# A change to a kernel

A Trainium2 kernel in raw Bass. Each change is traced through the code before it is run; then its result is given, and at the end why.

## The inputs

From the reference program:

~~~python
D_MODEL = 1024
BATCH = 1
SEQ = 512
DEPTH = 2
HEAD_DIM = 128
RET_HEADS = D_MODEL // (2 * HEAD_DIM)
RET_DK = HEAD_DIM
RET_DV = HEAD_DIM
HGRN_HEADS = D_MODEL // (2 * HEAD_DIM)
HGRN_DK = HEAD_DIM
HGRN_DV = HEAD_DIM
RET_WIDTH = RET_HEADS * RET_DV
HGRN_WIDTH = HGRN_HEADS * HGRN_DV
MIX_WIDTH = RET_WIDTH + HGRN_WIDTH
RET_QK_W = RET_HEADS * RET_DK
HGRN_QK_W = HGRN_HEADS * HGRN_DK
SPLIT_SIZES = (RET_QK_W, RET_QK_W, RET_WIDTH, RET_WIDTH,
               HGRN_QK_W, HGRN_QK_W, HGRN_WIDTH, HGRN_WIDTH)
IN_COLS = sum(SPLIT_SIZES)
D_FF = 2816
CONV_WIDTH = 3
CHUNK = 64
ROPE_BASE = 10000.0
EPS = 1e-6
N_MOD = 6
PLE_DIM = 256
HEAD_DIM_2 = 64
N_Q_HEADS = 16
N_KV_HEADS = 4
Q_PER_KV = N_Q_HEADS // N_KV_HEADS
WINDOW = 128
BLOCK = 128
ROPE_THETA = 10000.0
ATT_Q = N_Q_HEADS * HEAD_DIM_2
ATT_KV = N_KV_HEADS * HEAD_DIM_2
RW_HEADS = 16
RW_HEAD = 64
RW_DIM = RW_HEADS * RW_HEAD
DECAY_RANK = 64
ICLR_RANK = 64
GATE_RANK = 160
FFN_DIM = 2816
CONV_W = 3
def setup_inputs(seed=0):
    out = dict(first_inputs(seed))
    for name, value in second_inputs(seed + 1).items():
        if name != "x":
            out[name + "_2"] = value
    return out
def setup_inputs(seed=0):
    import zlib
    import numpy as np
    out = dict(_drawn_inputs(seed))
    spreads = {}
    factors = {'ret_norm_w': 6.259,
     'hgrn_norm_w': 5.295,
     'hgrn_lb_logits': 8.0,
     'norm2_w': 2.92,
     'conv_b': 8.0,
     'att_sinks_2': 4.739,
     'rw_gn_b_2': 4.947,
     'conv_b_2': 4.929}
    for name, (base, spread) in spreads.items():
        noise = np.random.default_rng([zlib.crc32(name.encode()), seed]).standard_normal(out[name].shape)
        drawn = base * np.exp(spread * noise) if base else spread * noise
        out[name] = __import__('jax').numpy.asarray(drawn.astype(out[name].dtype))
    for name, factor in factors.items():
        out[name] = (out[name] * factor).astype(out[name].dtype)
    return out
~~~

## The kernel

This version passes the check below. Parts that the changes do not touch are left out, as marked.

~~~python
from contextlib import ExitStack
import numpy as np
import concourse.bass as bass
from concourse import mybir
F32 = mybir.dt.float32
F32R = mybir.dt.float32r
I32 = mybir.dt.int32
ALU = mybir.AluOpType
ACT = mybir.ActivationFunctionType
AX = mybir.AxisListType
P = 128
D = 1024
S = 512
KD = D // P
DEPTH = 2
EPS = 1e-6
GN_EPS = 64e-5
FF = 2816
KF = FF // P
class Steps:
    def __init__(self, eng, own):
        self.eng, self.own, self.count, self.last = eng, own, 0, None
    def do(self, ins, signal=None):
        if signal is None:
            self.count += 1
            signal = (self.own, self.count)
        ins.then_inc(signal[0], 1)
        self.last = signal
        return signal
    def settle(self):
        if self.last is not None:
            self.eng.wait_ge(*self.last)
class Stage:
    def __init__(self, run, ctx, tag):
        self.run, self.nc, self.ctx, self.tag, self.sems = run, run.nc, ctx, tag, []
# ... lines 36 to 40 left out
    def sb(self, name, shape, dt=F32):
        return self.ctx.enter_context(self.nc.sbuf_tensor(f"{self.tag}_{name}", shape, dt))
# ... lines 43 to 62 left out
class Ring:
    COLS, FLAGS = 4096, 8
    def __init__(self, sc):
        self.hi, self.lo = sc.sb("w_hi", [P, self.COLS], F32R), sc.sb("w_lo", [P, self.COLS], F32R)
        self.hi_in = [sc.sem(f"w_hi_in{i}") for i in range(self.FLAGS)]
        self.lo_in = [sc.sem(f"w_lo_in{i}") for i in range(self.FLAGS)]
        self.neg_made, self.used = sc.sem("w_neg_made"), sc.sem("w_used")
        self.pieces, self.at, self.negated = [], 0, 0
    def append(self, src, width, flush):
# ... lines 72 to 74 left out
        before = sum(p[2] < end for p in self.pieces)
        self.pieces.append((src, width, self.at, before, flush))
        self.at += size
    def span(self, n):
        at, width = self.pieces[n][2] % self.COLS, self.pieces[n][1]
# ... lines 80 to 82 left out
    def load_high(self, pool, n):
        src, _, _, before, _ = self.pieces[n]
        if before:
            pool.wait_ge(self.used, before)
        pool.dma_start(self.hi[:, self.span(n)], src).then_inc(self.hi_in[n % self.FLAGS], 16)
    def add_raw(self, pool, n):
        pool.wait_ge(self.neg_made, n + 1)
        pool.dma_start(self.lo[:, self.span(n)], self.pieces[n][0], accum_op=ALU.add)\
            .then_inc(self.lo_in[n % self.FLAGS], 16)
    def stream(self, pool):
        added = 0
        for n, piece in enumerate(self.pieces):
# ... lines 95 to 98 left out
        while added < len(self.pieces):
            self.add_raw(pool, added)
            added += 1
    def negate(self, st, upto):
        while self.negated <= min(upto, len(self.pieces) - 1):
# ... lines 104 to 109 left out
def halved(units, count):
    out = [(i, src[:, 512 * h:512 * h + 512], 512, False) for h in range(2) for i, (src, _) in enumerate(units[:count])]
    out += [(i + count, src, width, i == 0) for i, (src, width) in enumerate(units[count:])]
# ... lines 113 to 115 left out
class Weights:
    def __init__(self, ring, stream):
        self.ring, self.hi, self.lo, self.base = ring, ring.hi, ring.lo, len(ring.pieces)
        self.widths, self.last = [], {}
        for i, (unit, src, width, flush) in enumerate(stream):
            ring.append(src, width, flush)
            self.widths.append(width)
            self.last[unit] = self.base + i + 1
        self.count = len(stream)
        self.taken = 0
        start = ring.pieces[self.base][2]
        own = [p[2] - start for p in ring.pieces[self.base:]]
        self.early, self.head = sum(at < 3072 for at in own), sum(at < 4096 for at in own)
    def done(self, units):
        return self.ring.used, self.last[units - 1]
    def high(self, st, unit):
# ... lines 132 to 137 stand in the diff
        pe.wait_ge(self.ring.lo_in[n % self.ring.FLAGS], self.ring.landed(n))
        return self.ring.span(n).start
    def blocks(self, pe, out, hh, hl, k0=0, first=True, last=True, ready=None):
        s, ks = self.take(pe), self.widths[self.taken - 1] // P
        for k in range(ks):
# ... lines 143 to 147 left out
            mm = pe.matmul(out, self.lo[:, a], hh[:, k0 + k, :], start=False, stop=last and k == ks - 1)
            if k == ks - 1:
                mm.then_inc(self.ring.used, 1)
            yield k
    def project(self, pe, out, hh, hl, k0=0, first=True, last=True, between=None, ready=None):
        for k in self.blocks(pe, out, hh, hl, k0, first, last, ready):
            if between is not None:
                between(k)
    def project_tokens(self, pe, outs, hh, hl, u, cols, hi_ready=None, lo_ready=None, after=None):
        s = self.take(pe)
        nk = D // cols
        for j in range(nk):
# ... lines 160 to 171 left out
            if j == nk - 1:
                mm.then_inc(self.ring.used, 1)
            if after is not None:
                after(k)
    def project_group(self, pe, outs, hh, hl, edge):
        for h in range(2):
            at = [self.take(pe) for _ in outs]
            for j in range(4):
                k = 4 * h + j
                edge.wait(pe, "hi", k + 1)
# ... lines 182 to 185 left out
                edge.wait(pe, "lo", k + 1)
                for s, out in zip(at, outs):
                    a = slice(s + j * P, s + (j + 1) * P)
                    mm = pe.matmul(out, self.hi[:, a], hl[:, k, :], start=False, stop=k == KD - 1)
                    if j == 3:
                        mm.then_inc(self.ring.used, 1)
class Edge:
    SUMS = {"sq": 8, "acc": 7, "sum": 1, "r": 1}
    TWICE = {"sq": 16, "acc": 14, "sum": 2, "r": 2}
    KINDS = {"first": {**SUMS, "xn": 8, "hi": 8, "h": 8, "lo": 8},
             "plain": {**SUMS, "x": 8, "xn": 8, "hi": 8, "h": 8, "lo": 8},
# ... lines 197 to 199 left out
             "last": {**SUMS, "x": 8},
             "again": {"xn": 8, "hi": 8, "lo": 8}}
    def __init__(self, run, kind):
        self.run, self.sems, self.base = run, run.edge_sems, dict(run.edge_base)
        for name, n in self.KINDS[kind].items():
            run.edge_base[name] += n
    def wait(self, eng, name, n):
        eng.wait_ge(self.sems[name], self.base[name] + n)
    def sig(self, name, n):
        return self.sems[name], self.base[name] + n
    def hi_ready(self, pe):
        return lambda k: self.wait(pe, "hi", k + 1)
    def lo_ready(self, pe):
        return lambda k: self.wait(pe, "lo", k + 1)
    def act_square(self, st, k, src, part=0):
        if k >= 2:
            self.wait(st.eng, "acc", 7 * part + k - 1)
        st.settle()
        st.do(st.eng.activation(self.run.w[:, k % 2, :], src, ACT.Square), self.sig("sq", 8 * part + k + 1))
    def dve_acc(self, st, k, part=0):
        acc, w = self.run.acc, self.run.w[:, k % 2, :]
        self.wait(st.eng, "sq", 8 * part + k + 1)
        st.settle()
        if k == 0:
            ins = st.eng.tensor_copy(acc[:, :], w)
        else:
            ins = st.eng.tensor_tensor(acc[:, :], acc[:, :], w, ALU.add)
        st.do(ins, self.sig("acc", 7 * part + k + 1))
    def pe_sum(self, pe, part=0):
        bank, ones = self.run.banks[6], self.run.ones
        self.wait(pe, "acc", 7 * part + 7)
        pe.matmul(bank[:, :], ones[:, :], self.run.acc[:, :], start=True, stop=False)
# ... lines 232 to 241 stand in the diff
        st.settle()
        st.do(st.eng.activation(run.rstd[:, :], run.rstd[:, :], ACT.Exp, scale=-0.5), self.sig("r", part + 1))
    def dve_norm(self, st):
        run = self.run
        self.wait(st.eng, "r", 1)
        for k in range(KD + 1):
            if k < KD:
                st.settle()
                st.do(st.eng.tensor_tensor(run.w[:, k % 3, :], run.x[:, k, :], run.rstd[:, :], ALU.mult),
                      self.sig("xn", k + 1))
            if k:
                self.wait(st.eng, "h", k)
                st.do(st.eng.tensor_tensor(run.hl[:, k - 1, :], run.w[:, (k - 1) % 3, :],
                                           run.hh[:, k - 1, :].bitcast(F32), ALU.subtract), self.sig("lo", k))
    def act_affine(self, st, k, scale, shift):
        run = self.run
        w = run.w[:, k % 3, :]
        self.wait(st.eng, "xn", k + 1)
        st.do(st.eng.activation(run.hh[:, k, :], w, ACT.Identity, scale=scale[:, k:k + 1], bias=shift[:, k:k + 1]),
              self.sig("hi", k + 1))
        st.settle()
        st.do(st.eng.activation(w, w, ACT.Identity, scale=scale[:, k:k + 1], bias=shift[:, k:k + 1]),
              self.sig("h", k + 1))
    def dve_add(self, st, k, y, gain):
        run = self.run
        if k == 0:
            self.wait(st.eng, "r", 1)
# ... lines 269 to 271 left out
        st.do(st.eng.scalar_tensor_tensor(out=run.x[:, k, :], in0=y, scalar=gain[:, k:k + 1], in1=run.x[:, k, :],
                                          op0=ALU.mult, op1=ALU.add), self.sig("x", k + 1))
    def dve_final(self, st, k, gain):
        run = self.run
        if k == 0:
            self.wait(st.eng, "r", 1)
        st.settle()
        st.do(st.eng.scalar_tensor_tensor(out=run.x[:, k, :], in0=run.x[:, k, :], scalar=gain[:, k:k + 1],
                                          in1=run.rstd[:, :], op0=ALU.mult, op1=ALU.mult), self.sig("x", 8 + k + 1))
    def act_high(self, st, k, scale, after=0):
        run = self.run
        self.wait(st.eng, "x", after + k + 1)
        st.settle()
        st.do(st.eng.activation(run.hh[:, k, :], run.x[:, k, :], ACT.Identity,
                                scale=1.0 if scale is None else scale[:, k:k + 1]), self.sig("hi", k + 1))
    def dve_low(self, st, k, scale):
        run = self.run
        self.wait(st.eng, "hi", k + 1)
        st.settle()
        hh, x = run.hh[:, k, :].bitcast(F32), run.x[:, k, :]
# ... lines 292 to 296 left out
        st.do(ins, self.sig("lo", k + 1))
    def dve_again(self, st, scale):
        run = self.run
        for k in range(KD + 1):
            if k < KD:
                st.settle()
                st.do(st.eng.tensor_tensor(run.w[:, k % 3, :], run.x[:, k, :], run.rstd[:, :], ALU.mult),
                      self.sig("xn", k + 1))
            if k:
                self.wait(st.eng, "hi", k)
                st.settle()
# ... lines 308 to 320 stand in the diff
        self.raw = sc.sb("ada_raw", [P, slots, 2, S]) if raw is None else raw
        self.ROWS, self.rows = rows, sc.sb("ada_rows", [P, rows, S])
        self.loaded = [sc.sem(f"ada_loaded{i}") for i in range(slots)]
        self.added, self.used = sc.sem("ada_added"), sc.sem("ada_used")
        self.steps, self.groups = len(sources), len(sources) // 4
    def load(self, sp, d):
        if d >= self.SLOTS:
            sp.wait_ge(self.added, d - self.SLOTS + 1)
        sp.dma_start(self.raw[:, d % self.SLOTS, :, :], self.src[d]).then_inc(self.loaded[d % self.SLOTS], 16)
    def add(self, st, d):
# ... lines 331 to 333 left out
        if d % 4 == 0 and g >= self.ROWS:
            st.eng.wait_ge(self.used, g - self.ROWS + 1)
        for j in range(2):
            k = 2 * (d % 4) + j
            w = self.raw[:, d % self.SLOTS, j, :]
# ... lines 339 to 345 left out
    def product(self, pe, g):
# ... lines 347 to 350 left out
        mm.then_inc(self.used, 1)
A_COLS = {"norm1": 8, "norm2": 8, "ret_w": 4, "hgrn_w": 4, "lb0": 4, "lb1": 4, "lsel": 1, "ada_b": 48,
          "conv0": KF, "conv1": KF, "conv2": KF, "conv_b": KF}
RW = 1024
B_COLS = {"norm_mix_pre": 8, "mu_r": 8, "mu_k": 8, "mu_v": 8, "mu_wa": 1, "mu_g": 2, "w0": 8, "a0": 8, "k_k": 8,
          "k_a": 8, "r_k": 8, "gn_w": 8, "gn_b": 8, "norm_mix_post": 8, "norm_ffn_pre": 8, "conv0": 2 * KF,
          "conv1": 2 * KF, "conv2": 2 * KF, "conv_b": 2 * KF, "norm_ffn_post": 8, "norm_ple": 8}
# ... lines 358 to 364 left out
B_AT, B_N = offsets(B_COLS)
# ... lines 366 to 370 left out
    hi = np.float32(6.28125)
# ... lines 372 to 392 left out
def prologue(run, io, edge, nxt):
    with ExitStack() as ctx:
# ... lines 395 to 423 left out
        def _(pool):
            edge.wait(pool, "acc", 2)
        @block.scalar
        def _(act):
# ... lines 428 to 430 left out
            act.wait_ge(rope_ready, 1)
            st.do(act.activation(run.b_cos[:, :], turns[:, :], ACT.Sin), (rope_made, 1))
            st.do(act.activation(run.b_sin[:, :], ang[:, :], ACT.Sin), (rope_made, 2))
# ... lines 434 to 439 stand in the diff
        @block.vector
        def _(dve):
            st = Steps(dve, own_v)
            for i, value in enumerate((EPS, 10.0 * float(np.log(2.0)), GN_EPS, 0.5)):
                st.do(dve.memset(run.eps[:, i:i + 1], value))
# ... lines 445 to 453 left out
            for d in range(16):
                ada.add(st, d)
                if d >= 9:
                    edge.dve_acc(st, d - 9)
# ... lines 458 to 460 left out
            dve.wait_ge(ada.used, 4)
# ... lines 462 to 479 left out
def mixer_a(run, io, l, ws, edge, after, nxt):
    with ExitStack() as ctx:
        sc = Stage(run, ctx, f"ma{l}")
        x, banks, mods, par = run.x, run.banks, run.mods, run.par_a[:, l, :]
        hh, hl = run.hh, run.hl
        mh, ml = sc.sb("m_hi", [P, KD, S], F32R), sc.sb("m_lo", [P, KD, S], F32R)
        first_out = 8 + 24
# ... lines 487 to 491 left out
        raw, sw = sc.sb("raw", [P, 2, S]), sc.sb("sw", [P, 2, S])
# ... lines 493 to 502 left out
        eb = run.spare[:, 2:4]
# ... lines 504 to 507 left out
        diff, qk = raw, sw
# ... lines 509 to 514 left out
        p_free = sc.sem("p_free")
        sw_in = [sc.sem("sw_in0"), sc.sem("sw_in1")]
# ... lines 517 to 522 left out
        ez_made, ezc_made, z_made = sc.sem("ez_made"), sc.sem("ezc_made"), sc.sem("z_made")
# ... lines 524 to 549 left out
        def _(act):
# ... lines 551 to 603 left out
            def head_rstd(H):
# ... lines 605 to 608 left out
                st.do(act.activation(orstd[:, :], banks[6][:, :], ACT.Ln, scale=1.0 / P, bias=run.eps[:, 0:1]),
# ... lines 610 to 613 left out
            for k in range(KD):
                edge.act_affine(st, k, run.scale, mods[:, l, 0:8])
                if k == 1:
                    ws.first_pieces(st, ws.head)
# ... lines 618 to 620 left out
            for n in range(8):
                ws.high(st, n + 1)
# ... lines 623 to 628 left out
            for G in range(9):
                J = G - 1
                for u in range(3):
                    i = 3 * G + u
                    if G < 8 or u == 0:
                        ws.high(st, 8 + i + 1)
# ... lines 635 to 662 left out
                    elif G < 4:
# ... lines 664 to 666 left out
                        st.do(act.activation(raw[:, u, :], banks[i % 2][:, :], ACT.Copy), (p_free, i + 1))
                        st.settle()
                        act.dma_start(sw[0:64, u, :], raw[64:128, u, :]).then_inc(sw_in[u], 16)
                        act.dma_start(sw[64:128, u, :], raw[0:64, u, :]).then_inc(sw_in[u], 16)
                    elif u == 0:
# ... lines 672 to 675 left out
                        st.do(act.activation(ez, banks[i % 2][:, :], ACT.Exp, scale=-1.0), (p_free, i + 1))
                    else:
                        silu_parts(i, qin[(G - 4) % 2])
                        if G == 4:
                            exps(0, [1, 2])
# ... lines 681 to 689 stand in the diff
        def _(pe):
            eye, ones = run.eye, run.ones
            six = [0]
# ... lines 693 to 784 left out
            for G in range(8):
                for u in range(3):
                    i = 3 * G + u
                    if i >= 2:
                        pe.wait_ge(p_free, i - 1)
# ... lines 790 to 796 left out
            pe.wait_ge(p_free, 24)
            pe.wait_ge(merged_made, 7)
            early = [ws.blocks(pe, banks[n][:, :], mh, ml) for n in range(2)]
# ... lines 800 to 807 left out
            for n in range(2, KD):
                after.wait(pe, "x", n - 1)
                ws.project(pe, banks[n % 2][:, :], mh, ml)
            pe.wait_ge(*ws.done(first_out + KD))
# ... lines 812 to 869 left out
        def rotate(st, h, u):
            dve, r = st.eng, rot[:, h % 2, u, :]
            dve.wait_ge(sw_in[u], 32 * (h + 1))
# ... lines 873 to 878 left out
        def forget(st, h, i):
            dve = st.eng
            dve.wait_ge(p_free, i + 1)
            st.settle()
            st.do(dve.tensor_scalar(ez, ez, float(np.exp(np.float32(43.0))), None, ALU.min), (ezc_made, h + 1))
        def forget_sums(st, h):
            dve = st.eng
            dve.wait_ge(z_made, h + 1)
# ... lines 887 to 915 left out
        def keep_level(st, h, li):
# ... lines 917 to 921 left out
            if li == 0:
                dve.wait_ge(o_made, HEADS + h)
                own = run.eye[:, :].unsqueeze(1).broadcast_to([P, 4, P])
                ins = dve.tensor_tensor(out, src, own, ALU.mult)
            else:
                own = masks[:, li - 1, :].unsqueeze(1).broadcast_to([P, 4, P])
# ... lines 928 to 945 left out
        def _(dve):
# ... lines 947 to 1018 left out
            if ada:
                dve.wait_ge(ada.used, ada.groups)
                st.settle()
# ... lines 1022 to 1033 stand in the diff
    return halved([(io["a_wgv"][l, n], D) for n in range(2 * KF)] + down_units(io["a_wd"], l), 4)
def ffn_a(run, io, l, ws, edge, after, nxt):
    with ExitStack() as ctx:
        sc = Stage(run, ctx, f"fa{l}")
        x, banks, mods, par = run.x, run.banks, run.mods, run.par_a[:, l, :]
        hh, hl = run.hh, run.hl
        yh = [sc.sb("y_hi0", [P, 2 * KD, S], F32R), sc.sb("y_hi1", [P, KF - 2 * KD, S], F32R)]
        yl0 = sc.sb("y_lo0", [P, 2 * KD, S], F32R)
        with run.nc.sbuf_tensor(f"fa{l}_ada_raw", [P, 3, 2, S], F32) as raw:
            pass
        yl = [yl0, sc.sb("y_lo1", [P, KF - 2 * KD, S], F32R)]
        ada = Ada(sc, run, [io["ada"][1, g, d] for g in range(12) for d in range(4)], 3, raw, 4) if l == 0 else None
# ... lines 1046 to 1064 left out
        def _(act):
            st = Steps(act, own_a)
            edge.act_rstd(st)
            for k in range(KD):
# ... lines 1069 to 1074 stand in the diff
                    ws.high(st, 2 * j + 2)
                    act.wait_ge(*ws.done(2 * j + 1))
                    if j >= 2:
# ... lines 1078 to 1082 left out
                    st.settle()
                    st.do(act.activation(conv[:, (j - 1) % 2, :], conv[:, (j - 1) % 2, :], ACT.Silu,
                                         bias=col("conv_b", j - 1)), (silu_made, j))
# ... lines 1086 to 1092 stand in the diff
            sc.leave(act)
        @block.tensor
        def _(pe):
            ws.project_group(pe, [banks[b][:, :] for b in (0, 2, 1, 3)], hh, hl, edge)
            sc.enter(pe)
            for j in range(2, KF):
# ... lines 1099 to 1105 left out
            for n in range(KD):
                if n >= 2:
                    after.wait(pe, "x", n - 1)
                for part in range(3):
                    ready = (lambda k: pe.wait_ge(lo_made, 2 * KD * (part // 2) + k + 1)) if n == 0 else None
                    ws.project(pe, banks[4 + n % 2][:, :], yh[part // 2], yl[part // 2], k0=KD * (part % 2),
                               first=part == 0, last=part == 2, ready=ready)
            pe.wait_ge(*ws.done(2 * KF + 3 * KD))
            sc.leave(pe)
            after.pe_sum(pe)
        @block.vector
        def _(dve):
# ... lines 1118 to 1125 left out
            for j in range(KF + 1):
                if j < KF:
# ... lines 1128 to 1153 left out
            if ada:
                dve.wait_ge(ada.used, ada.groups)
                st.settle()
# ... lines 1157 to 1169 stand in the diff
    out = []
    for n in range(KD):
        for k0 in range(0, KF, KD):
            k1 = min(k0 + KD, KF)
# ... lines 1174 to 1179 left out
def sigmoid_steps(st, dst, src, signal, half, bias=0.0, free=None):
    act = st.eng
    st.settle()
    st.do(act.activation(dst, src, ACT.Tanh, scale=0.5, bias=bias), free)
    st.settle()
    st.do(act.activation(dst, dst, ACT.Identity, scale=0.5, bias=half), signal)
# ... lines 1186 to 1197 left out
def attention_b(run, io, l, ws, edge, again, nxt, mixed):
    with ExitStack() as ctx:
        sc = Stage(run, ctx, f"at{l}")
        half = run.eps[:, 3:4]
        banks, par = run.banks, run.par_b[:, l, :]
        hh, hl = run.hh, run.hl
        gain = par[:, B_AT["norm_mix_pre"][0]:B_AT["norm_mix_pre"][1]]
        oh, ol = sc.sb("o_hi", [P, KD, S], F32R), sc.sb("o_lo", [P, KD, S], F32R)
        raw, sw, rot = sc.sb("raw", [P, 2, S]), sc.sb("sw", [P, 2, S]), sc.sb("rot", [P, 2, S])
# ... lines 1207 to 1217 left out
        p_free, v_used = sc.sem("p_free"), sc.sem("v_used")
        sw_in = [sc.sem("sw_in0"), sc.sem("sw_in1")]
# ... lines 1220 to 1228 left out
            return banks[(0, 1, 7)[i] if i < 3 else (i - 3) % 2]
        @block.sync
        def _(sp):
# ... lines 1232 to 1237 stand in the diff
            st = Steps(act, own_a)
            def exps(t):
                b = t % 3
# ... lines 1241 to 1266 left out
            nr = 0
            for n in range(20):
                ws.high(st, n + 1)
# ... lines 1270 to 1276 left out
                if n < 12:
                    b = nr % 2
                    if nr >= 2:
# ... lines 1280 to 1289 stand in the diff
                        st.settle()
                        st.do(act.activation(v_scale[:, :], banks[6][:, 0:4], ACT.Copy))
                        for t in range(4):
                            st.settle()
                            st.do(act.activation(v_tok[:, t, :], banks[2 + t][:, 0:256], ACT.Identity,
                                                 scale=v_scale[:, t:t + 1]), (v_used, t + 1))
                else:
# ... lines 1297 to 1303 stand in the diff
            sc.leave(act)
        @block.tensor
        def _(pe):
# ... lines 1307 to 1349 left out
            for h in range(2):
                at = [ws.take(pe) for _ in range(3)]
                for j in range(4):
                    k = 4 * h + j
                    tile, cols = slice(j * P, (j + 1) * P), slice(at[2] + j * 256, at[2] + (j + 1) * 256)
                    edge.wait(pe, "hi", k + 1)
# ... lines 1356 to 1363 left out
                    edge.wait(pe, "lo", k + 1)
                    for u in range(2):
                        a = slice(at[u] + j * P, at[u] + (j + 1) * P)
                        mm = pe.matmul(banks[u][:, :], ws.hi[:, a], hl[:, k, :], start=False, stop=k == KD - 1)
                        if j == 3:
                            mm.then_inc(ws.ring.used, 1)
# ... lines 1370 to 1372 left out
                    if j == 3:
                        mm.then_inc(ws.ring.used, 1)
            edge.pe_sum(pe, 1)
            sc.enter(pe)
            for n in range(4, 20):
                i = n - 2
                if i == 3:
                    edge.wait(pe, "r", 2)
# ... lines 1381 to 1386 left out
                elif i >= 3:
                    pe.wait_ge(p_free, i - 2 if i < 5 else i - 1)
# ... lines 1389 to 1405 left out
        def _(dve):
# ... lines 1407 to 1448 left out
            edge.wait(dve, "r", 2)
# ... lines 1450 to 1455 left out
            def rotate(nr):
                b = nr % 2
                r = kpad[:, nr, P:P + S] if nr < 2 else rot[:, nr % 2, :]
                if nr >= 4:
                    dve.wait_ge(s_made, 4 * (nr - 4) + 4)
                dve.wait_ge(sw_in[b], 64 * (nr // 2 + 1))
# ... lines 1462 to 1494 left out
def rwkv_b(run, io, l, ws, again, nxt, y_all, y_hi, y_lo, gate):
    with ExitStack() as ctx:
        sc = Stage(run, ctx, f"rw{l}")
        half = run.eps[:, 3:4]
        banks, par = run.banks, run.par_b[:, l, :]
        hh, hl = run.hh, run.hl
# ... lines 1501 to 1519 left out
        p_free, pd_free, pn_free = sc.sem("p_free"), sc.sem("pd_free"), sc.sem("pn_free")
# ... lines 1521 to 1580 left out
        def _(pe):
# ... lines 1582 to 1705 left out
            again.wait(pe, "lo", KD)
# ... lines 1707 to 1765 left out
            def do(*args, signal=None, **how):
                st.settle()
                st.do(act.activation(*args, **how), signal)
# ... lines 1769 to 1892 left out
            def do(ins, signal=None):
                st.do(ins, signal)
                st.settle()
# ... lines 1896 to 2059 left out
def mix_b(run, io, l, ws, edge, nxt, mixed, gate, yh, yl, mh):
    with ExitStack() as ctx:
        sc = Stage(run, ctx, f"mx{l}")
        banks, par = run.banks, run.par_b[:, l, :]
        sc.sb("y_split", [P, 2 * KD, S])
        ml = sc.sb("m_lo", [P, KD, S], F32R)
        y_free, ml_made, z_made = sc.sem("y_free"), sc.sem("ml_made"), sc.sem("z_made")
        own_a, own_v = sc.sem("own_a"), sc.sem("own_v")
        block = run.block
        gain = par[:, B_AT["norm_mix_post"][0]:B_AT["norm_mix_post"][1]]
        scale = par[:, B_AT["norm_ffn_pre"][0]:B_AT["norm_ffn_pre"][1]]
# ... lines 2071 to 2075 left out
        def _(act):
            st = Steps(act, own_a)
            sc.enter(act)
            for m in range(KD):
                ws.high(st, m + 1)
                act.wait_ge(*ws.done(m + 1))
# ... lines 2082 to 2090 stand in the diff
                if k == 1:
# ... lines 2092 to 2097 stand in the diff
        @block.tensor
        def _(pe):
            for m in range(KD):
# ... lines 2101 to 2106 left out
            for m in range(KD):
                if m >= 2:
                    pe.wait_ge(z_made, m - 1)
# ... lines 2110 to 2115 left out
        def _(dve):
            st = Steps(dve, own_v)
            sc.enter(dve)
            for m in range(KD):
# ... lines 2120 to 2123 left out
                st.do(dve.tensor_tensor(mixed[:, m, :], mixed[:, m, :], gate[:, m, :], ALU.add))
                st.settle()
                st.do(dve.tensor_copy(mh[:, m, :], mixed[:, m, :]))
                st.settle()
# ... lines 2128 to 2138 stand in the diff
                if k:
                    edge.dve_low(st, k - 1, scale)
            for k in range(KD - 1):
                edge.dve_acc(st, k, 1)
            st.settle()
            sc.leave(dve)
def units_fb(io, l):
    return halved([(io["b_wup"][l, n], D) for n in range(2 * KF)] + down_units(io["b_wd"], l), 4)
def ffn_b(run, io, l, ws, edge, after, nxt):
    with ExitStack() as ctx:
        sc = Stage(run, ctx, f"fb{l}")
        banks, par = run.banks, run.par_b[:, l, :]
        hh, hl = run.hh, run.hl
        col = b_columns(par)
        yh, yl = sc.sb("y_hi", [P, KF, S], F32R), sc.sb("y_lo", [P, KF, S], F32R)
# ... lines 2154 to 2160 left out
        lo_made, z_made = sc.sem("y_lo_made"), sc.sem("z_made")
        own_a, own_v = sc.sem("own_a"), sc.sem("own_v")
        block = run.block
        gain = par[:, B_AT["norm_ffn_post"][0]:B_AT["norm_ffn_post"][1]]
# ... lines 2165 to 2169 left out
        def _(act):
            st = Steps(act, own_a)
            sc.enter(act)
            for j in range(KF):
                ws.high(st, 2 * j + 2)
                act.wait_ge(conv_made, 2 * j + 1)
                c = conv[:, (2 * j) % 4, :]
                st.settle()
                st.do(act.activation(c, c, ACT.Gelu_apprx_tanh, bias=col("conv_b", 2 * j)), (gelu_made, j + 1))
# ... lines 2179 to 2185 stand in the diff
            sc.leave(act)
        @block.tensor
        def _(pe):
# ... lines 2189 to 2191 left out
            for n in range(4, 2 * KF):
                pe.wait_ge(a_free, n - 3)
                ws.project(pe, banks[n % 4][:, :], hh, hl)
            for m in range(KD):
                if m >= 2:
                    pe.wait_ge(z_made, m - 1)
                for part, k0 in enumerate(range(0, KF, KD)):
                    ready = (lambda k: pe.wait_ge(lo_made, k + 1)) if m == 0 else None
                    ws.project(pe, banks[4 + m % 2][:, :], yh, yl, k0=k0, first=part == 0, last=part == 2, ready=ready)
            pe.wait_ge(*ws.done(2 * KF + 3 * KD))
            sc.leave(pe)
        @block.vector
        def _(dve):
            st = Steps(dve, own_v)
            def do(ins, signal=None):
                st.do(ins, signal)
                st.settle()
            sc.enter(dve)
            do(dve.memset(a_in[:, :, 0:2], 0.0))
            edge.wait(dve, "r", 2)
# ... lines 2212 to 2219 left out
            for n in range(2 * KF):
# ... lines 2221 to 2226 left out
                                                in1=conv[:, b, :], op0=ALU.mult, op1=ALU.add),
                       (conv_made, n + 1) if j == 2 else None)
                if n >= 2 and n % 2 == 0:
# ... lines 2230 to 2239 stand in the diff
                if k:
                    after.dve_low(st, k - 1, None)
            st.settle()
# ... lines 2243 to 2247 left out
def ple_b(run, io, l, ws, edge, after, nxt):
    with ExitStack() as ctx:
        sc = Stage(run, ctx, f"pl{l}")
        x, banks, par = run.x, run.banks, run.par_b[:, l, :]
        hh, hl = run.hh, run.hl
        half = run.eps[:, 3:4]
        ge = sc.sb("ge", [P, KD, S])
        sig = sc.sb("sig", [P, 2, S])
        e_done, e_kept, g_free, sig_made, ge_made = (sc.sem("e_done"), sc.sem("e_kept"), sc.sem("g_free"),
                                                     sc.sem("sig_made"), sc.sem("ge_made"))
        out_done = sc.sem("out_done") if nxt is None else None
        own_a, own_v = sc.sem("own_a"), sc.sem("own_v")
        block = run.block
        gain = par[:, B_AT["norm_ple"][0]:B_AT["norm_ple"][1]]
        at = B_AT["norm_mix_pre"]
        scale = run.par_b[:, 1, at[0]:at[1]]
        @block.sync
        def _(sp):
            sc.enter_and_clear(sp)
            if nxt is None:
                for k in range(KD):
                    after.wait(sp, "x", k + 1)
# ... lines 2270 to 2273 left out
        def _(act):
            st = Steps(act, own_a)
            def keep_e(m):
                if m % 4 == 3:
                    act.wait_ge(*ws.done(1 if m == 3 else 3))
                else:
# ... lines 2280 to 2291 stand in the diff
                act.wait_ge(*ws.done(4 + m))
# ... lines 2293 to 2303 stand in the diff
            if nxt:
                for k in range(KD):
                    after.act_high(st, k, scale)
                    if k == 1:
# ... lines 2308 to 2313 stand in the diff
        @block.tensor
        def _(pe):
            edge.pe_sum(pe)
            sc.enter_sems(pe)
            e0, e1, p = (ws.take(pe) for _ in range(3))
            for m in range(KD):
# ... lines 2320 to 2329 left out
                if m == 3:
                    mm.then_inc(ws.ring.used, 1)
                elif m == KD - 1:
                    mm.then_inc(ws.ring.used, 2)
# ... lines 2334 to 2336 left out
            for k in range(KD):
                edge.wait(pe, "lo", k + 1)
                for u, s in enumerate((a, b)):
# ... lines 2340 to 2343 left out
                    if k == KD - 1:
                        mm.then_inc(ws.ring.used, 1)
# ... lines 2346 to 2351 left out
            after.pe_sum(pe)
        @block.vector
        def _(dve):
            st = Steps(dve, own_v)
            sc.enter(dve)
            for m in range(KD):
                dve.wait_ge(sig_made, m + 1)
                st.settle()
                st.do(dve.tensor_tensor(ge[:, m, :], ge[:, m, :], sig[:, m % 2, :], ALU.mult), (ge_made, m + 1))
                if m:
                    after.dve_acc(st, m - 1)
            for k in range(KD + 1):
                if k < KD:
                    after.dve_add(st, k, ge[:, k, :], gain)
                if k and nxt:
                    after.dve_low(st, k - 1, scale)
            if nxt:
                for k in range(KD - 1):
                    after.dve_acc(st, k, 1)
            st.settle()
            sc.leave(dve)
def final_norm_a(run, edge, nxt):
    with ExitStack() as ctx:
# ... lines 2375 to 2378 left out
        scale = run.par_b[:, 0, at[0]:at[1]]
# ... lines 2380 to 2384 left out
        def _(act):
# ... lines 2386 to 2388 left out
            for k in range(KD):
                edge.act_high(st, k, scale, 8)
                if k == 1:
# ... lines 2392 to 2397 stand in the diff
            sc.leave(act)
        @block.tensor
        def _(pe):
# ... lines 2401 to 2403 left out
        def _(dve):
# ... lines 2405 to 2411 left out
            for k in range(KD - 1):
                edge.dve_acc(st, k, 1)
# ... lines 2414 to 2416 left out
class Run:
    CONSTS = 16 * (3 + 2 * DEPTH)
    def __init__(self, nc, ctx, block):
        self.nc, self.block, self.stages = nc, block, []
        def sb(name, shape, dt=F32):
            return ctx.enter_context(nc.sbuf_tensor(name, shape, dt))
        def sem(name):
            return ctx.enter_context(nc.semaphore(name))
        self.sb, self.sem = sb, sem
        self.banks = [ctx.enter_context(nc.psum_tensor(f"bank{i}", [P, 512], F32)) for i in range(8)]
        self.x = sb("x", [P, KD, S])
        self.hh, self.hl = sb("h_hi", [P, KD, S], F32R), sb("h_lo", [P, KD, S], F32R)
        self.w, self.acc, self.rstd = sb("w", [P, 3, S]), sb("acc", [P, S]), sb("rstd", [P, S])
        self.c_act = sb("c_act", [P, KD])
        self.mods, self.scale, self.final_w = sb("mods", [P, DEPTH, 48]), sb("scale", [P, KD]), sb("final_w", [P, KD])
        self.ones, self.eye = sb("ones", [P, P]), sb("eye", [P, P])
        self.eps, self.spare = sb("eps", [P, 4]), sb("spare", [P, 4])
# ... lines 2434 to 2436 left out
        self.edge_sems = {n: sem(f"edge_{n}_made") for n in ("x", "sq", "acc", "sum", "r", "xn", "hi", "h", "lo")}
        self.y_made = sem("y_made")
        self.edge_base = {n: 0 for n in self.edge_sems}
def layer_b(run, io, l, ws, edges, nxt):
    with ExitStack() as ctx:
        mixed = ctx.enter_context(run.nc.sbuf_tensor(f"mixed{l}", [P, KD, S], F32))
        attention_b(run, io, l, ws["at", l], edges["at", l], edges["rw", l], ws["rw", l], mixed)
        with run.nc.sbuf_tensor(f"m_hi{l}", [P, KD, S], F32R) as mh:
# ... lines 2445 to 2447 left out
        with run.nc.sbuf_tensor(f"y_hi{l}", [P, KD, S], F32R) as yh, run.nc.sbuf_tensor(f"y_lo{l}", [P, KD, S], F32R) as yl:
            pass
        rwkv_b(run, io, l, ws["rw", l], edges["rw", l], ws["mx", l], y_all, yh, yl, gate)
        mix_b(run, io, l, ws["mx", l], edges["fb", l], ws["fb", l], mixed, gate, yh, yl, mh)
    ffn_b(run, io, l, ws["fb", l], edges["fb", l], edges["pl", l], ws["pl", l])
    ple_b(run, io, l, ws["pl", l], edges["pl", l], edges["end", l], nxt)
def program(nc, io):
    with ExitStack() as ctx:
        block = ctx.enter_context(nc.Block())
        run = Run(nc, ctx, block)
        ring = Ring(run)
        ws, edges = {}, {}
        for l in range(DEPTH):
            ws["ma", l] = Weights(ring, units_ma(io, l))
            ws["fa", l] = Weights(ring, units_fa(io, l))
            edges["ma", l] = Edge(run, "plain" if l else "first")
            edges["fa", l] = Edge(run, "plain")
        for l in range(DEPTH):
            for name, units in (("at", units_at), ("rw", units_rw), ("mx", units_mx), ("fb", units_fb), ("pl", units_pl)):
                ws[name, l] = Weights(ring, units(io, l))
            edges["at", l] = edges["end", l - 1] if l else Edge(run, "final")
            edges["rw", l] = Edge(run, "again")
            edges["fb", l], edges["pl", l] = Edge(run, "post"), Edge(run, "bare")
            edges["end", l] = Edge(run, "post" if l + 1 < DEPTH else "last")
        prologue(run, io, edges["ma", 0], ws["ma", 0])
        for l in range(DEPTH):
            mixer_a(run, io, l, ws["ma", l], edges["ma", l], edges["fa", l], ws["fa", l])
            last = l + 1 == DEPTH
            ffn_a(run, io, l, ws["fa", l], edges["fa", l], edges["at", 0] if last else edges["ma", l + 1],
# ... lines 2477 to 2622 left out
~~~

## The check

Each version is built for the chip and then run in the instruction-level simulator with its race detector on. The run must end, and the outputs must be finite and agree with the reference within bounds. A version can fail by a data race, a semaphore race, a deadlock, NaN or inf, wrong values, a read of memory that it has not written, or a refusal by the build. The simulator fills memory that was never written with NaN and refuses most reads of bytes that still belong to an earlier tile.

## Change 1, to the kernel above

~~~diff
--- before.py
+++ after.py
@@ -132,6 +132,11 @@
         self.ring.negate(st, self.last[min(unit + 1, max(self.last))] - 1)
     def first_pieces(self, st, count):
         self.ring.negate(st, self.base + count - 1)
+    def released(self, st, used):
+        own = self.ring.pieces[self.base:self.base + self.count]
+        count = sum(before <= used for _, _, _, before, _ in own)
+        if count:
+            self.first_pieces(st, count)
     def take(self, pe):
         n = self.base + self.taken
         self.taken += 1
@@ -232,10 +237,11 @@
         self.wait(pe, "sq", 8 * part + 8)
         pe.matmul(bank[:, :], ones[:, :], self.run.w[:, 1, :], start=False, stop=True)\
             .then_inc(self.sems["sum"], 1)
+    def act_ready(self, st):
+        st.settle()
+        st.do(st.eng.activation(self.run.spare[:, 0:1], self.run.eps[:, 0:1], ACT.Ln))
     def act_rstd(self, st, part=0):
         run = self.run
-        st.settle()
-        st.do(st.eng.activation(run.spare[:, 0:1], run.eps[:, 0:1], ACT.Ln))
         self.wait(st.eng, "sum", part + 1)
         st.settle()
         st.do(st.eng.activation(run.rstd[:, :], run.banks[6][:, :], ACT.Ln, scale=1.0 / D, bias=run.eps[:, 0:1]))
@@ -308,13 +314,12 @@
                 st.do(st.eng.scalar_tensor_tensor(out=run.hl[:, k - 1, :], in0=run.w[:, (k - 1) % 3, :],
                                                   scalar=scale[:, k - 1:k], in1=run.hh[:, k - 1, :].bitcast(F32),
                                                   op0=ALU.mult, op1=ALU.subtract), self.sig("lo", k))
-    def act_again(self, st, scale):
+    def act_again_one(self, st, k, scale):
         run = self.run
-        for k in range(KD):
-            self.wait(st.eng, "xn", k + 1)
-            st.settle()
-            st.do(st.eng.activation(run.hh[:, k, :], run.w[:, k % 3, :], ACT.Identity, scale=scale[:, k:k + 1]),
-                  self.sig("hi", k + 1))
+        self.wait(st.eng, "xn", k + 1)
+        st.settle()
+        st.do(st.eng.activation(run.hh[:, k, :], run.w[:, k % 3, :], ACT.Identity, scale=scale[:, k:k + 1]),
+              self.sig("hi", k + 1))
 class Ada:
     def __init__(self, sc, run, sources, slots=2, raw=None, rows=2):
         self.run, self.src, self.SLOTS = run, sources, slots
@@ -434,6 +439,7 @@
             act.wait_ge(x_in, 16)
             for k in range(KD):
                 edge.act_square(st, k, run.x[:, k, :])
+            edge.act_ready(st)
             nxt.first_pieces(st, 2)
             st.settle()
             sc.leave(act)
@@ -681,9 +687,11 @@
             for n in range(KD):
                 ws.high(st, first_out + n + 1)
                 if n == KD - 1:
-                    nxt.first_pieces(st, nxt.early)
+                    after.act_ready(st)
                 after.wait(act, "x", n + 1)
                 after.act_square(st, n, x[:, n, :])
+                if n < KD - 1:
+                    nxt.released(st, ws.last[first_out + n])
             st.settle()
             sc.leave(act)
         @block.tensor
@@ -1022,12 +1030,12 @@
                 at = A_AT["ada_b"][0]
                 st.do(dve.tensor_tensor(mods[:, 0, 16:48], banks[7][:, 0:32], par[:, at + 16:at + 48], ALU.add))
             for n in range(KD):
+                if n:
+                    after.dve_acc(st, n - 1)
                 dve.wait_ge(*ws.done(first_out + n + 1))
                 st.settle()
                 st.do(dve.scalar_tensor_tensor(out=x[:, n, :], in0=banks[n % 2][:, :], scalar=mods[:, l, 16 + n:17 + n],
                                                in1=x[:, n, :], op0=ALU.mult, op1=ALU.add), after.sig("x", n + 1))
-                if n:
-                    after.dve_acc(st, n - 1)
             st.settle()
             sc.leave(dve)
 def units_fa(io, l):
@@ -1069,6 +1077,7 @@
                 edge.act_affine(st, k, run.scale, mods[:, l, 24:32])
                 if k == 1:
                     ws.first_pieces(st, 8)
+            ws.high(st, 4)
             sc.enter(act)
             for j in range(KF + 1):
                 if j < KF:
@@ -1086,7 +1095,8 @@
             for n in range(KD):
                 ws.high(st, 2 * KF + 3 * n + 3)
                 if n == KD - 1:
-                    nxt.first_pieces(st, nxt.early)
+                    nxt.released(st, ws.last[2 * KF + 3 * n])
+                    after.act_ready(st)
                 after.wait(act, "x", n + 1)
                 after.act_square(st, n, x[:, n, :])
             st.settle()
@@ -1157,13 +1167,13 @@
                 at = A_AT["ada_b"][0]
                 st.do(dve.tensor_tensor(mods[:, 1, :], banks[7][:, 0:48], run.par_a[:, 1, at:at + 48], ALU.add))
             for n in range(KD):
+                if n:
+                    after.dve_acc(st, n - 1)
                 dve.wait_ge(*ws.done(2 * KF + 3 * (n + 1)))
                 st.settle()
                 st.do(dve.scalar_tensor_tensor(out=x[:, n, :], in0=banks[4 + n % 2][:, :],
                                                scalar=mods[:, l, 40 + n:41 + n], in1=x[:, n, :],
                                                op0=ALU.mult, op1=ALU.add), after.sig("x", n + 1))
-                if n:
-                    after.dve_acc(st, n - 1)
             st.settle()
             sc.leave(dve)
 def down_units(w, l):
@@ -1232,6 +1242,12 @@
             sc.enter_and_clear(sp)
             sp.dma_start(band[:, :], io["b_band"]).then_inc(const_in, 16)
             sp.dma_start(sink[:, :], io["b_sink"][l]).then_inc(const_in, 16)
+            for nr in range(2 + KD):
+                b = nr % 2
+                sp.wait_ge(p_free, nr + 1)
+                for q in range(4):
+                    sp.dma_start(sw[32 * q:32 * q + 32, b, :], raw[32 * (q ^ 1):32 * (q ^ 1) + 32, b, :])\
+                        .then_inc(sw_in[b], 16)
             sc.leave(sp)
         @block.scalar
         def _(act):
@@ -1280,10 +1296,6 @@
                         act.wait_ge(rot_made, nr - 1)
                     st.settle()
                     st.do(act.activation(raw[:, b, :], bank_of(i)[:, :], ACT.Copy), (p_free, i + 1))
-                    st.settle()
-                    for q in range(4):
-                        act.dma_start(sw[32 * q:32 * q + 32, b, :], raw[32 * (q ^ 1):32 * (q ^ 1) + 32, b, :])\
-                            .then_inc(sw_in[b], 16)
                     nr += 1
                     if n == 4:
                         act.wait_ge(v_scaled, 1)
@@ -1297,7 +1309,11 @@
                     m = n - 12
                     act.wait_ge(gs_made, m + 1)
                     sigmoid_steps(st, mixed[:, m, :], mixed[:, m, :], (ga_made, m + 1), half)
-            again.act_again(st, gain)
+            ws.high(st, 21)
+            for k in range(KD):
+                again.act_again_one(st, k, gain)
+                if k == 3:
+                    ws.high(st, 22)
             ws.high(st, 27)
             nxt.first_pieces(st, nxt.early)
             st.settle()
@@ -2082,9 +2098,11 @@
             for m in range(KD):
                 ws.high(st, KD + m + 1)
                 if m == KD - 1:
-                    nxt.first_pieces(st, nxt.early)
+                    edge.act_ready(st)
                 act.wait_ge(*ws.done(KD + m + 1))
                 edge.act_square(st, m, banks[m % 2][:, :])
+                if m < KD - 1:
+                    nxt.released(st, ws.last[KD + m])
             edge.act_rstd(st)
             for k in range(KD):
                 edge.act_high(st, k, scale)
@@ -2092,6 +2110,8 @@
                     nxt.first_pieces(st, nxt.head)
             for k in range(KD):
                 edge.act_square(st, k, run.x[:, k, :], 1)
+            edge.act_ready(st)
+            nxt.first_pieces(st, nxt.head + 2)
             edge.act_rstd(st, 1)
             st.settle()
             sc.leave(act)
@@ -2128,11 +2148,11 @@
                 st.do(dve.tensor_tensor(ml[:, m, :], mixed[:, m, :], mh[:, m, :].bitcast(F32), ALU.subtract),
                       (ml_made, m + 1))
             for m in range(KD):
-                edge.wait(dve, "sq", m + 1)
-                st.settle()
-                st.do(dve.tensor_copy(mixed[:, m, :], banks[m % 2][:, :]), (z_made, m + 1))
                 if m:
                     edge.dve_acc(st, m - 1)
+                edge.wait(dve, "sq", m + 1)
+                st.settle()
+                st.do(dve.tensor_copy(mixed[:, m, :], banks[m % 2][:, :]), (z_made, m + 1))
             for k in range(KD + 1):
                 if k < KD:
                     edge.dve_add(st, k, mixed[:, k, :], gain)
@@ -2179,7 +2199,8 @@
             for m in range(KD):
                 ws.high(st, 2 * KF + 3 * m + 3)
                 if m == KD - 1:
-                    nxt.first_pieces(st, nxt.early)
+                    nxt.released(st, ws.last[2 * KF + 3 * m])
+                    after.act_ready(st)
                 act.wait_ge(*ws.done(2 * KF + 3 * (m + 1)))
                 after.act_square(st, m, banks[4 + m % 2][:, :])
             st.settle()
@@ -2230,10 +2251,10 @@
                     finish(n // 2 - 1)
             finish(KF - 1)
             for m in range(KD):
+                if m:
+                    after.dve_acc(st, m - 1)
                 after.wait(dve, "sq", m + 1)
                 do(dve.tensor_copy(down[:, m, :], banks[4 + m % 2][:, :]), (z_made, m + 1))
-                if m:
-                    after.dve_acc(st, m - 1)
             for k in range(KD + 1):
                 if k < KD:
                     after.dve_add(st, k, down[:, k, :], gain)
@@ -2280,12 +2301,17 @@
                     act.wait_ge(e_done, m + 1 - m // 4)
                 st.settle()
                 st.do(act.activation(ge[:, m, :], banks[m % 4][:, :], ACT.Copy), (e_kept, m + 1))
-            ws.first_pieces(st, ws.head)
+            ws.first_pieces(st, 3)
             edge.act_rstd(st)
             sc.enter_sems(act)
             for k in range(KD):
                 keep_e(k)
                 edge.act_high(st, k, None)
+                if k == 1:
+                    ws.first_pieces(st, 4)
+                if k == 3:
+                    ws.first_pieces(st, 5)
+            ws.first_pieces(st, 7)
             sc.enter(act)
             for m in range(KD):
                 ws.high(st, 3 + m + 1)
@@ -2293,11 +2319,13 @@
                 if m >= 2:
                     act.wait_ge(ge_made, m - 1)
                 sigmoid_steps(st, sig[:, m % 2, :], banks[4 + m % 2][:, :], (sig_made, m + 1), half, free=(g_free, m + 1))
+                if m == KD - 1:
+                    after.act_ready(st)
                 if m:
                     act.wait_ge(ge_made, m)
                     after.act_square(st, m - 1, ge[:, m - 1, :])
-            if nxt:
-                nxt.first_pieces(st, nxt.early)
+                if nxt and m < KD - 1:
+                    nxt.released(st, ws.last[3 + m])
             act.wait_ge(ge_made, KD)
             after.act_square(st, KD - 1, ge[:, KD - 1, :])
             after.act_rstd(st)
@@ -2308,6 +2336,8 @@
                         nxt.first_pieces(st, nxt.head)
                 for k in range(KD):
                     after.act_square(st, k, x[:, k, :], 1)
+                after.act_ready(st)
+                nxt.first_pieces(st, nxt.head + 2)
                 after.act_rstd(st, 1)
             st.settle()
             sc.leave(act)
@@ -2392,6 +2422,8 @@
                     nxt.first_pieces(st, nxt.head)
             for k in range(KD):
                 edge.act_square(st, k, run.x[:, k, :], 1)
+            edge.act_ready(st)
+            nxt.first_pieces(st, nxt.head + 2)
             edge.act_rstd(st, 1)
             sc.enter(act)
             st.settle()
~~~

### Trace

1. Hunks in order.
 - `Weights.released`: new, counts pieces with `before <= used` and negates them.
 - `act_ready`: the dummy `Ln` (`eps[:, 0:1]` into `spare[:, 0:1]`) split from `act_rstd`.
 - `act_again` becomes `act_again_one`.
 - Prologue: `act_ready` after the squares.
 - `mixer_a`: `early` call replaced by `released` per n; DVE accumulation moved ahead of the x update.
 - `ffn_a`: `ws.high(st, 4)` before `sc.enter`; `released` in the last trip; same DVE move.
 - `attention_b`: half-swaps of `raw` into `sw` move from the ACT queue to the SP queue behind `p_free`; `high(21)` and `high(22)` around the again loop.
 - `mix_b`, `ffn_b`: same pattern; `mix_b` adds `first_pieces(head + 2)`.
 - `ple_b`: head negation split into 3, 4, 5, 7; `released` per m; `head + 2`.
 - `final_norm_a`: `act_ready`, `head + 2`.

2. Ring rule. `load_high` waits `used >= before`; ACT's `negate` must follow the landing of the high half; the PE's `take` waits `lo_in`. ACT therefore blocks in an early negate until `used` reaches `before`. The hazard is ACT blocking on a `used` value that itself needs a later ACT step. `before` counts pieces with `p[2] < end`, and `at` only grows, so `before` never falls along the stream. `released` thus takes a prefix, and the older unfinished pieces it also negates have smaller `before`.

3. `mixer_a`. At n=0 ACT passes `after.wait(act, "x", 1)`, whose DVE write follows `ws.done(first_out + 1)`, which is `last[first_out]`. `released` gets that same key, so every awaited slot is already free. At n=6 the key is `last[first_out + 6]`, covered by x=7. At n=7 nothing is released. The pool may first need `add_raw` of earlier pieces, but ACT negates in order, so that `neg_made` count comes first. Lines 95 to 98, the pool's lag, are left out.

4. Does the DVE move form a cycle? At n=1 `dve_acc(0)` waits sq 1, which ACT signals after x=1, set in trip 0. At n=4 `dve_acc(3)` waits sq 4; ACT's square 3 needs acc 2, made in trip 2. At n=7 `dve_acc(6)` gives acc 7, the value `pe_sum` wants. The PE's project n waits x n-1, which is set two trips earlier. No cycle. In `mix_b`, trip m runs acc(m-1), then waits sq m+1; ACT's square m needs acc m-1, made in trip m-1. The PE waits `z_made` m-1, from trip m-2. `ffn_b` is the same, with banks 4 and 5.

5. `ffn_a` and `ffn_b`, last trip: `released(st, ws.last[2 * KF + 3 * 7])` lets ACT wait for the first of three parts of output 7. `ws.high` has just negated all own pieces. The PE's trip 7 waits x 6 (or `z_made` 6), which needs squares no later than ACT's trip 5. That count is reached without ACT's square 7.

6. `ffn_a`'s `ws.high(st, 4)` negates through unit 5. Units 0 to 3 are eight halves of 512, filling 4096 columns. Unit 4 needs pieces 0 and 1 used; unit 5 needs pieces 2 and 3. Those finish in `project_group` with h=0, which needs hi 4 and lo 4. All eight `act_affine` calls precede the new line, `dve_norm` needs only their `h` signals, and the PE's group stands before `sc.enter(pe)`. It closes.

7. `head + 2` for attention (`ple_b` and `final_norm_a`). In h=0 the PE takes 512, 512 and 1024 columns, so the head is 6 pieces; pieces 6 and 7 need the three h=0 pieces used. ACT has issued all `act_high` and part-1 squares. The printed PE order is both h groups, then `edge.pe_sum(pe, 1)`, then `sc.enter(pe)`. `act_rstd(st, 1)` must wait for that sum in any case, so the new wait is for an earlier point on the same path. For `mix_b`, the PE's start in `ffn_b` (lines 2189 to 2191) is left out; pieces 8 and 9 there need h=0 pieces, whose hi and lo exist before this point, and the printed loop starting at 4 fits a group ahead of it.

8. Could eight flags alias with ten pieces? Piece 8 shares a flag with piece 0. Its load waits until piece 0 is used, and that use came after both ACT's wait on `hi_in` and the PE's on `lo_in`. No semaphore race there.

9. `ple_b`. `first_pieces(3)` covers e0, e1 and p. At k=1 piece 3 is negated. At k=3 piece 4 needs e0's slot, taking 1024-column pieces; `keep_e(3)` has waited `done(1)`. After the loop pieces 5 and 6 need e1 and p, and `keep_e(7)` has waited `done(3)`. The PE's a and b are units 3 and 4, supplied at k=1 and k=3. `released` sits level with `if m:` and uses `last[3 + m]`, already awaited by `done(4 + m)`; `if nxt` guards the last layer.

10. Attention swaps on SP. ACT's copy signals `(p_free, i + 1)`. With units 2 and 3 for V and the PE's `i = n - 2`, i equals nr for ten rotations, so SP's `nr + 1` names that copy's completion. At nr=0 and 1 the buffers are fresh and SP stands after its own `enter_and_clear`. At nr=2, ACT waited `rot_made` 1 before copying; `rotate(0)` waited `sw_in[0] >= 64`, four DMAs of 16, so the old reads of `raw[0]` had landed and `sw[0]` had been read. SP inherits that through `p_free` 3. At nr=9, `rotate` wants `sw_in[1]` at 320, which is five rounds of 64. The full count means landed data, as the Trainium skill's DMA page states. Rounds on one `sw_in` are separated by `rotate`.

11. Could another engine add to `p_free` early? The printed gate branch only waits `gs_made` and applies the sigmoid on `mixed`; who frees gate banks lies in left-out lines. The printed lines show no second incrementer.

12. Again loop. `high(21)` reaches unit 22, needing unit 18's slot; `high(22)` reaches 23, needing unit 19's. ACT has passed `gs_made` 8, which by the branch's structure follows the PE's n=19. Order of hi signals is unchanged, so `dve_again` still advances.

13. `act_ready` operands: ACT reads `eps[:, 0:1]`, written by a DVE memset. In the prologue ACT's square 7 has waited acc 6, later on the DVE than a settled memset count. `spare[:, 0:1]` is disjoint from `eb = run.spare[:, 2:4]`, and each call settles first.

14. Weighing: no fault is found. The riskiest new access is SP's DMA between `raw` and `sw`, closed by `sp.wait_ge(p_free, nr + 1)` together with ACT's `rot_made` wait. The next risk is ACT blocking in `first_pieces(head + 2)`, closed by the PE's group standing before `pe_sum`. The left-out pool lag and `p_free` lines keep some doubt. The forecast is a pass.

Verdict before the run: it passes the check (chance of passing: 80 in 100).

### Result

The version passed the check. It also gave the right result on a Trainium2 chip.

## Why change 1 passed

A near version deadlocked:

~~~text
DeadlockException: Deadlock detected!
simulate(): machine quiescent with 6 timeline(s) still parked — deadlock:
  Core 0: PL waits for PE, PE waits for DVE, DVE waits for ACT, ACT waits for PL.
  Core 0: PL is stuck at I-41893 (DMACopy, kernel.py:87): w_used (Sem130) is 300 and must be >= 301. PE I-22691 (Matmult, kernel.py:151) would add 1, but comes 24 instructions after I-22667, where PE is stuck; 249 more instructions would add to it.
[cut]
~~~

From that version to this one:

~~~diff
--- before.py
+++ after.py
@@ -135,5 +135,7 @@
     def released(self, st, used):
         own = self.ring.pieces[self.base:self.base + self.count]
-        self.first_pieces(st, sum(before <= used for _, _, _, before, _ in own))
+        count = sum(before <= used for _, _, _, before, _ in own)
+        if count:
+            self.first_pieces(st, count)
     def take(self, pe):
         n = self.base + self.taken
~~~

The fragile place is `released` when none of the next stage's pieces is free. The new method negates up to `self.base + count - 1`. With `count` 0 that index is `base - 1`, the last piece of the stage still running. `if count:` skips the call.

Without the guard, ACT negates the running stage's whole remaining tail. It waits there for a high half that the pool cannot load until `used` reaches `before`. The near version's message shows this ring: PL waits for `w_used` 301 at 300, PE waits for DVE, DVE for ACT, ACT for PL.

The message names no stage; `mix_b` likely fits. With its output pieces 1024 columns wide, output 7 of the second group needs output 3's slot. ACT at m=0 is stuck after its first square. DVE copies output 0 and then needs square 2, so `z_made` stays 1. PE at m=3 waits for `z_made` 2, before the matmuls that would add to `w_used`.

In the passing version a nonzero count covers only pieces whose `before` is at most the `used` value passed in. In `mixer_a`, `mix_b` and `ple_b` ACT has already awaited that value, directly or through `x`. In the last trip of `ffn_a` and `ffn_b` it has not: the value is reached with the first of output 7's three parts, which the PE finishes without ACT's square 7. Lower-index pieces need no more, since `before` does not fall. The rule comes from the code; the message confirms the wait ring.

The trace in hindsight. Step 2 decided it, with steps 3 and 9, where `released` takes a prefix whose slots are already free, and step 5, where the one slot that may not be free yet is freed without ACT. The trace never asked what happens at `count` 0, where `base - 1` lies in the running stage; step 1 left the guard out of its summary, and step 3's n=0 trip speaks of the awaited slots as free without checking whether any piece qualifies. So the closure of the risk that bit the near version was only half made. Steps 3, 7 and 11 rested in part on left-out lines, as they said: the pool's lag, the start of `ffn_b` and `p_free`. The pass settles those doubts for this version.

To carry over. When a helper prefetches up to `base + count - 1` from a computed count, run it with count 0 and see whose pieces it then demands, and whether the engine that calls it must still act to free their slots.
